# A change to a kernel

A Trainium2 kernel in Tile. Each change is traced through the code before it is run; then its result is given, and at the end why.

## The inputs

From the reference program:

~~~python
D_MODEL = 1024
BATCH = 1
SEQ = 256
DEPTH = 2
GRID_W = 64
CTX_LEN = 256
EPS = 1e-6
N_MOD = 6
F_GROUPS = 4
F_GROUP_DIM = 64
F_WIDTH = F_GROUPS * F_GROUP_DIM
NA_HEADS = 8
NA_HEAD_DIM = 64
NA_WIDTH = NA_HEADS * NA_HEAD_DIM
WIN_H = 8
WIN_W = 16
Q_BLOCK = 16
KEY_SPAN = Q_BLOCK + WIN_W
CONV_GROUPS = 4
CONV_GROUP_DIM = 64
CONV_WIDTH = CONV_GROUPS * CONV_GROUP_DIM
CONV_K = 3
N_BRANCH = 3
Q_OFF = F_WIDTH
K_OFF = Q_OFF + NA_WIDTH
V_OFF = K_OFF + NA_WIDTH
U_OFF = V_OFF + NA_WIDTH
B_OFF = U_OFF + CONV_WIDTH
C_OFF = B_OFF + CONV_WIDTH
G_OFF = C_OFF + CONV_WIDTH
PROJ_WIDTH = G_OFF + N_BRANCH * D_MODEL
SPLITS = (Q_OFF, K_OFF, V_OFF, U_OFF, B_OFF, C_OFF, G_OFF)
D_FF = 2816
N_EXPERTS = 8
TOP_K = 2
D_FF_EXPERT = 3584
N_DENSE = (DEPTH + 1) // 2
N_MOE = DEPTH // 2
kernel_name = "hybrid_fnet_natten_shortconv_moe_dit"
_drawn_inputs = setup_inputs
def setup_inputs(seed: int = 0) -> dict:
    key = jax.random.key(seed)
    ks = jax.random.split(key, 24)
    f32 = jnp.float32
    D = D_MODEL
    def nrm(k, shape, scale):
        return jax.random.normal(k, shape, f32) * scale
    return {
        "x": nrm(ks[0], (BATCH, SEQ, D), 1.0),
        "c": nrm(ks[1], (BATCH, D), 1.0),
        "ctx": nrm(ks[2], (BATCH, CTX_LEN, D), 1.0),
        "c_ctx": nrm(ks[3], (D,), 1.0),
        "norm1_g": 1.0 + nrm(ks[4], (DEPTH, D), 0.1),
        "norm2_g": 1.0 + nrm(ks[5], (DEPTH, D), 0.1),
        "w_ada": nrm(ks[6], (DEPTH, D, N_MOD * D), 0.5 * D ** -0.5),
        "b_ada": nrm(ks[7], (DEPTH, N_MOD * D), 0.01),
        "w_in": nrm(ks[8], (DEPTH, D, PROJ_WIDTH), D ** -0.5),
        "conv_w": nrm(ks[9], (DEPTH, CONV_K, CONV_WIDTH), CONV_K ** -0.5),
        "na_rpb": nrm(ks[10], (DEPTH, NA_HEADS, 2 * WIN_H - 1, 2 * WIN_W - 1), 0.1),
        "w_fourier": nrm(ks[11], (DEPTH, F_WIDTH, D), F_WIDTH ** -0.5),
        "w_na": nrm(ks[12], (DEPTH, NA_WIDTH, D), NA_WIDTH ** -0.5),
        "w_conv_out": nrm(ks[13], (DEPTH, CONV_WIDTH, D), CONV_WIDTH ** -0.5),
        "w_out": nrm(ks[14], (DEPTH, D, D), D ** -0.5),
        "ffn_w_gate": nrm(ks[15], (N_DENSE, D, D_FF), D ** -0.5),
        "ffn_w_up": nrm(ks[16], (N_DENSE, D, D_FF), D ** -0.5),
        "ffn_w_down": nrm(ks[17], (N_DENSE, D_FF, D), D_FF ** -0.5),
        "moe_router": nrm(ks[18], (N_MOE, D, N_EXPERTS), D ** -0.5),
        "moe_w_gate": nrm(ks[19], (N_MOE, N_EXPERTS, D, D_FF_EXPERT), D ** -0.5),
        "moe_w_up": nrm(ks[20], (N_MOE, N_EXPERTS, D, D_FF_EXPERT), D ** -0.5),
        "moe_w_down": nrm(ks[21], (N_MOE, N_EXPERTS, D_FF_EXPERT, D), D_FF_EXPERT ** -0.5),
        "final_g": 1.0 + nrm(ks[22], (D,), 0.1),
    }
def setup_inputs(seed=0):
    import zlib
    import numpy as np
    out = dict(_drawn_inputs(seed))
    spreads = {}
    factors = {}
    for name, (base, spread) in spreads.items():
        noise = np.random.default_rng([zlib.crc32(name.encode()), seed]).standard_normal(out[name].shape)
        drawn = base * np.exp(spread * noise) if base else spread * noise
        out[name] = jnp.asarray(drawn.astype(out[name].dtype))
    for name, factor in factors.items():
        out[name] = (out[name] * factor).astype(out[name].dtype)
    return out
~~~

## The kernel

This version passes the check below. Parts that the changes do not touch are left out, as marked.

~~~python
from contextlib import ExitStack
import numpy as np
import concourse.bass as bass
import concourse.tile as tile
from concourse import mybir
F32 = mybir.dt.float32
F32R = mybir.dt.float32r
I32 = mybir.dt.int32
U32 = mybir.dt.uint32
AF = mybir.ActivationFunctionType
ALU = mybir.AluOpType
AX = mybir.AxisListType
PE, ACT, DVE = mybir.EngineType.PE, mybir.EngineType.Activation, mybir.EngineType.DVE
TAIL = (PE, ACT)
CHAIN = {PE, DVE}
P = 128
D = 1024
KD = 8
S = 256
T = 512
L = 2
GW = 64
EPS = 1e-6
FF = 22
FF_GROUPS = ((0, 8), (8, 8), (16, 6))
NE = 8
FE = 7
NEG = -1e30
RING = 12
SCRATCH = 2048
HALVES = 5
SIDE = (0, 2, 2, 2, 2, 2, 3, 3)
SPLITS = (6, 9, 11, 13, 14, 14, 16, 16)
LAG = ((), (), (0, 1), (2,), (3, 4), (5,), (6,), (7,))
START = (("a0", 0), ("a0", 1), ("v", 0), ("a0", 2), ("a0", 3), ("qk", 2), ("a0", 4), ("a0", 5), ("v", 1), ("a0", 6), ("a0", 7), ("qk", 3))
DENSE = (("q1 k1", "f0", "f1", "A0 A1", "q2", "k2", "u0", "u1", "q3", "k3", "B0 B1", "c0", "c1", "b0", "b1", "", ""),
         ("f0", "f1 u0", "u1 q2", "k2", "A0 q3", "k3", "B0 c0", "c1 b0", "b1"))
EARLY = (("cc", (KD, 2)), ("sel2", (2,)), ("g1", (L, KD)), ("bada", (L, 48)), ("ident", (P,)))
LATER = (("g2", (L, KD)), ("gf", (KD,)), ("convw", (L, 2, 3)), ("tri", (P,)), ("iot", (P,)),
         ("router", (KD, 32)), ("sel8", (NE,)))
FOURIER = (("cd", (S,)), ("cl", (2, S)), ("nsl", (2, S)))
class Stream:
    def __init__(self, net, plan, ahead, parts, aside=0):
        self.aside = aside
        self.net, self.plan, self.ahead, self.parts = net, plan, ahead, parts
        self.units = [(i, j) for i, (_, _, nu, _, _) in enumerate(plan) for j in range(nu)]
        self.loaded, self.raws, self.halves = 0, {}, 0
        self.at, self.made, self.count, self.ready = 0, 0, 0, {}
        self.alive, self.kept, self.used = [], {}, []
        self.hold = len(self.units)
    def load(self, upto):
        nc = self.net.nc
        while self.loaded < min(upto, len(self.plan)):
            _, src, _, n, pool = self.plan[self.loaded]
            if pool is None:
                if self.halves == HALVES:
                    return
                self.halves += 1
            eng = nc.gpsimd if self.loaded < self.aside else nc.sync
            if pool is None:
                t = self.net.halves()
                for j in range(2):
                    eng.dma_start(t[j], src[:, j * D:(j + 1) * D])
            else:
                t = pool.tile([P, 2048], F32, tag="raw", name="raw")
# ... lines 66 to 68 left out
    def upto(self, n=None):
        self.hold = len(self.units) if n is None else n
        self.make()
    def make(self):
        net = self.net
        while self.made < self.hold:
            i, j = self.units[self.made]
            key, _, nu, n, _ = self.plan[i]
            whole = key[0] in ("a0", "at")
            if not whole and len(self.alive) == len(self.parts) or self.made > self.at + 8:
                return
            self.load(i + self.ahead)
            if i not in self.raws:
                return
            raw = self.raws[i]
            if whole:
                self.ready[self.made] = raw
            else:
                m = n // nu
                wh, wl = self.parts[self.count % len(self.parts)]
                h = wh.tile([P, 1024], F32R, tag="wh", name="wh")
                lo = wl.tile([P, 1024], F32R, tag="wl", name="wl")
                net.split(h[:, :m], lo[:, :m], raw[:, j * m:(j + 1) * m])
                self.ready[self.made] = (h, lo)
                self.alive.append(self.made)
                self.count += 1
            if j == nu - 1:
                del self.raws[i]
            self.made += 1
    def next(self, *key, keep=False):
        i, _ = self.units[self.at]
        assert self.plan[i][0] == key, (self.plan[i][0], key)
        self.free()
        u = self.ready.pop(self.at)
        self.halves -= self.plan[i][4] is None
        if keep:
            self.kept[id(u)] = self.at
        else:
            self.used = [self.at]
        self.at += 1
        return u
    def free(self, *units):
        for x in self.used + [self.kept.pop(id(u)) for u in units]:
            if x in self.alive:
                self.alive.remove(x)
        self.used = []
        self.make()
class Net:
    def __init__(self, nc, tc, es, a):
        self.nc, self.tc, self.a = nc, tc, a
        pool = lambda name, bufs=1, **kw: es.enter_context(tc.tile_pool(name=name, bufs=bufs, **kw))
        self.cst = pool("cst")
        self.wraw = pool("wraw", 3)
        self.wh = pool("wh", 4)
        self.wl = pool("wl", 4)
        self.ps = pool("ps", 8, space=bass.MemoryType.PSUM)
        self.tmp = pool("tmp", 2)
    def bank(self):
        return self.ps.tile([P, 512], F32, tag="ps", name="ps")
    def t2(self, dt=F32):
        return self.tmp.tile([P, T], dt, tag="t2", name="t2", bufs=5)
    def act(self, out, x, func, **kw):
        self.last = self.nc.scalar.activation(out, x, func, **kw).ins
    def after_last(self, inst):
        self.tc.add_manual_dep(inst.ins, self.last.name,
                               mybir.DependencyInfo(mybir.DependencyClass.NoSync, mybir.DependencyReason.DATA),
                               reason="table")
    def table(self, func):
        self.after_last(self.nc.scalar.preload_act_table(func))
    def split(self, h, lo, src):
        self.nc.scalar.copy(h, src)
        self.nc.vector.tensor_sub(lo, src, h.bitcast(F32))
    def mm3(self, ps, wh, wl, xh, xl, start, stop):
        nc = self.nc
        nc.tensor.matmul(ps, wh, xh, start=start, stop=False)
        nc.tensor.matmul(ps, wh, xl, start=False, stop=False)
        nc.tensor.matmul(ps, wl, xh, start=False, stop=stop)
    def unit_mm(self, todo, x, n0, n1, k0=0, nk=KD, ks=None):
        xh, xl = x
        for k in range(nk) if ks is None else ks:
            c = slice((k0 + k) * P, (k0 + k + 1) * P)
            for ps, (h, lo) in todo:
                self.mm3(ps[:, n0:n1], h[:, c], lo[:, c], xh(k)[:, n0:n1], xl(k)[:, n0:n1], k == 0, k == nk - 1)
def pairs(pool, n, name, dt, w=T, bufs=None):
    ts = [pool.tile([P, 2, w], dt, tag=f"w{w}", name=f"{name}{i}", bufs=bufs) for i in range((n + 1) // 2)]
    return lambda k: ts[k // 2][:, k % 2]
def side(l):
    if l == 0:
        blocks = iter(range(16, 48, 2))
        return [[(next(blocks), 2) for _ in range(n)] for n in SIDE]
    return [[(2 * i, 2 if i < 8 else 1)] for i in range(24)]
def make_plan(a, net):
    plan = []
    add = lambda key, src, nu=2, n=2048: plan.append((key, src, nu, n, None if key[0] == "a0" else net.wraw))
    def mixing(l, side):
        w = a["w_in"][l]
        if l == 0:
            for n, i in START:
                if n == "a0":
                    add((n, i), a["w_a0"][i], 1)
                else:
                    add((n, l), w[i])
        else:
            for n, i in (("qk", 2), ("qk", 3), ("v", 0), ("v", 1)):
                add((n, l), w[i])
        order = (("f", 6), ("qk", 4), ("u", 7), ("qk", 5), ("c", 9), ("b", 8))
        for i in (0, 1, 2, 3, 4, 5) if l == 0 else (0, 2, 1, 3, 4, 5):
            n, j = order[i]
            add((n, l), w[j])
        for m in range(KD):
            add(("gb", l), a["w_gb"][l, 2 * m])
            add(("gb", l), a["w_gb"][l, 2 * m + 1])
            for b, _ in side[m] if side else ():
                add(("at", l, b), a["w_at"][l, b // 2], 1)
        for g in range(4):
            add(("out", l), a["w_out"][l, g])
    mixing(0, side(0))
    side1 = side(1)
    for f0, nf in FF_GROUPS:
        for f in range(f0, f0 + nf):
            add(("gu",), a["w_gu"][f])
            for m, _ in side1[f]:
                add(("at", 1, m), a["w_at"][1, m // 2], 1)
        for g in range(4):
            n = 2 * nf * P
            add(("dn",), a["w_dn"][g, :, f0 * P * 2:f0 * P * 2 + n], 2, n)
            if f0 + nf == FF:
                for m, _ in side1[FF + g] if g < 2 else ():
                    add(("at", 1, m), a["w_at"][1, m // 2], 1)
    mixing(1, [])
    return plan
def expert_plan(a, pools):
    plan, n = [], 0
    steps = [(e, f) for e in range(NE) for f in range(FE)]
    for i in range(len(steps) + 1):
        srcs = []
        if i < len(steps):
            e, f = steps[i]
            srcs += [(("g", e, f), a["moe_g"][e, f, hf]) for hf in range(2)]
            srcs += [(("u", e, f), a["moe_u"][e, f, hf]) for hf in range(2)]
        if i > 0:
            e, f = steps[i - 1]
            srcs += [(("d", e, f), a["moe_d"][e, f, hf]) for hf in range(2)]
        for key, src in srcs:
            plan.append((key, src, 2, 2048, pools[n % len(pools)]))
            n += 1
    return plan
def build(nc, tc, a, out):
    with ExitStack() as es:
        net = Net(nc, tc, es, a)
        cst, tmp = net.cst, net.tmp
        st = Stream(net, make_plan(a, net), 3, [(net.wh, net.wl)] * 4)
        def packed(name, parts, pool, eng):
            sizes = [int(np.prod(sh)) for _, sh in parts]
            t = pool.tile([P, sum(sizes)], F32, name=name)
            eng.dma_start(t, a[name])
            views, o = [], 0
            for (_, sh), n in zip(parts, sizes):
# ... lines 227 to 229 left out
                if len(sh) == 3:
                    v = v.rearrange("p (a b c) -> p a b c", a=sh[0], b=sh[1])
                views.append(v)
                o += n
            return views
        cc, sel2, g1, bada, ident = packed("early", EARLY, cst, nc.scalar)
        first = ExitStack()
        ctx = first.enter_context(tc.tile_pool(name="ctx", bufs=1, reuse_waits="tile"))
        res = [p.tile([P, KD, S], F32, name=f"res{s}") for s, p in enumerate((cst, ctx))]
        def load_x(s):
            for k in range(0, KD, 4):
                nc.sync.dma_start(res[s][:, k:k + 4], a["xT"][:, s, k:k + 4])
        ones = cst.tile([P, P], F32, name="ones")
        nc.vector.memset(ones, 1.0)
        eps = cst.tile([P, 1], F32, name="eps")
        nc.vector.memset(eps, EPS)
        cs = ctx.tile([P, KD, 32], F32, name="cs")
        nc.vector.memset(cs, 0.0)
        net.act(cs[:, :, 0:2], cc, AF.Silu)
        net.table(AF.Sqrt)
        mods = [cst.tile([P, 48, 2], F32, name=f"mod{l}") for l in range(L)]
        sc0 = cst.tile([P, KD, 2], F32, name="sc0")
        def mod_first(k):
            w = st.next("a0", k)
            pm = net.bank()
            for kk in range(KD):
                q = kk % 4
                nc.tensor.matmul(pm[32 * q:32 * q + 32, :S], cs[:, kk, :], w[kk // 4][:, q * S:(q + 1) * S],
                                 start=kk < 4, stop=kk >= 4)
            row = net.t2()
            nc.scalar.copy(row[:, :S], pm[:, :S])
            return pm, row
        def mod_first_end(k, pm, row):
            pt = pm[:, S:S + 4].rearrange("p (a b) -> p a b", a=2)
            for j in range(2):
                nc.tensor.matmul(pt[:, j], row[:, j * P:(j + 1) * P], sel2, start=True, stop=True)
            nc.vector.tensor_tensor(mods[0][:, k:k + KD + 1:KD], pt,
                                    bada[:, 0, k:k + KD + 1:KD, None].to_broadcast([P, 2, 2]), op=ALU.add)
            nc.vector.scalar_tensor_tensor(sc0[:, k], mods[0][:, KD + k], 1.0,
                                           g1[:, 0, k:k + 1].to_broadcast([P, 2]), op0=ALU.add, op1=ALU.mult)
        def mod_blocks(l, m, ns, csb, junk):
            w = st.next("at", l, m)
            for j in range(2):
                for s in range(ns):
                    nc.vector.tensor_tensor_reduce(junk, w[:, j * D:(j + 1) * D], csb[s], 1.0,
                                                   bada[:, l, m + j:m + j + 1], ALU.mult, ALU.add,
                                                   mods[l][:, m + j, s:s + 1])
        def scales(l, which, g, ns=2):
            t = cst.tile([P, KD, 2], F32, name=f"sc{l}{which}")
            nc.vector.scalar_tensor_tensor(
                t[:, :, :ns], mods[l][:, (3 * which + 1) * KD:(3 * which + 2) * KD, :ns], 1.0,
                g[:, l, :, None].to_broadcast([P, KD, ns]), op0=ALU.add, op1=ALU.mult)
            return t
        acc = cst.tile([P, T], F32, name="acc")
        LAT, CTX, ALL = (0, S), (S, T), (0, T)
        lastsq = {}
        def square(k, cols):
            c = slice(*cols)
            sq = net.t2() if k else acc
            for c0 in range(cols[0], cols[1], S):
                nc.scalar.activation(sq[:, c0:c0 + S], res[c0 // S][:, k], AF.Square)
                lastsq[c0, c0 + S] = sq
            if 0 < k < KD - 1:
                nc.vector.tensor_add(acc[:, c], acc[:, c], sq[:, c])
        def rms(cols):
            pm = net.bank()
            n = (cols[1] - cols[0]) // P
            for t in range(n):
                c0 = cols[0] + t * P
                for x in (acc, lastsq[c0 // S * S, c0 // S * S + S]):
                    nc.tensor.matmul(pm[:, t:t + 1], x[:, c0:c0 + P], ones[:, 0:1], start=x is acc, stop=x is not acc)
            return root(pm[:, 0:n])
        def root(sums):
            rt = tmp.tile([P, 4], F32, tag="rt", name="rt", bufs=2)[:, :sums.shape[-1]]
            net.act(rt, sums, AF.Sqrt, bias=eps, scale=1.0 / D)
            nc.vector.reciprocal(rt, rt)
            return rt
        def spread(rt):
            n = rt.shape[-1]
            pm = net.bank()
            for t in range(n):
                nc.tensor.matmul(pm[:, t * P:(t + 1) * P], rt[:, t:t + 1].to_broadcast([P, P]), ident,
                                 start=True, stop=True)
            return pm[:, :n * P]
        R = {}
        def rstd(cols):
            R[cols[0]] = spread(rms(cols))
        def norm_chunk(l, which, sc, hx, k, *parts):
            t = net.t2()
            todo = [(cols[0] // S, slice(*cols), *(x(k)[:, cols[0]:cols[1]] for x in hx),
                     mods[l][:, 3 * which * KD + k, cols[0] // S:cols[0] // S + 1]) for cols in parts]
            with tc.high_priority() if k < 3 and LAT in parts else ExitStack():
                for s, c, _, _, _ in todo:
                    nc.vector.scalar_tensor_tensor(t[:, c], res[s][:, k], sc[:, k, s:s + 1], R[s * S],
                                                   op0=ALU.mult, op1=ALU.mult)
                for _, c, hh, _, sh in todo:
                    net.act(hh, t[:, c], AF.Identity, bias=sh)
                for _, c, hh, hl, sh in todo:
                    nc.vector.scalar_tensor_tensor(hl, t[:, c], sh, hh.bitcast(F32), op0=ALU.add, op1=ALU.subtract)
        def gated_add(l, which, m, pm, cols):
            for s in range(cols[0] // S, cols[1] // S):
                c = slice(s * S, s * S + S)
                nc.vector.scalar_tensor_tensor(
                    res[s][:, m], pm[:, c], mods[l][:, (3 * which + 2) * KD + m, s:s + 1], res[s][:, m],
                    op0=ALU.mult, op1=ALU.add)
        def project_out(l, which, unit, x, nk, m, cols, last, between=None):
            pm = net.bank()
            half = nk // 2
            net.unit_mm([(pm, unit)], x, cols[0], cols[1], 0, nk, range(half))
            if between:
                between()
            net.unit_mm([(pm, unit)], x, cols[0], cols[1], 0, nk, range(half, nk))
            gated_add(l, which, m, pm, cols)
            if last:
                square(m, cols)
        def into_norm(l, which, key, x, nk, m0):
            us = [st.next(*key, keep=True) for _ in range(2)]
            for j in range(2):
                project_out(l, which, us[j], x, nk, m0 + j, LAT, True)
            project_out(l, which, us[0], x, nk, m0, CTX, True)
            st.free(us[0])
            with tc.high_priority():
                rt = rms(LAT)
            def between():
                with tc.high_priority():
                    R[0] = spread(rt)
            project_out(l, which, us[1], x, nk, m0 + 1, CTX, True, between)
            st.free(us[1])
        later = []
        def mixing(act, den, to_gates, gate, own, l, wide, beside=None):
            last = l == L - 1
            nq = S if last else T
            streams = (0,) if last else (0, 1)
            hx = pairs(to_gates, KD, "hh", F32R), pairs(to_gates, KD, "hl", F32R)
            v = pairs(act, 4, "v", F32, T, wide)
            def project(unit, n):
                pm = net.bank()
                net.unit_mm([(pm, unit)], hx, 0, n)
                return pm
            def values(pv, unit, kk, i, ts=range(4)):
                (h, lo), k, c = unit, 2 * kk + i, slice(i * 512, i * 512 + 512)
                for t in ts:
                    r = slice(t * P, t * P + P)
                    net.mm3(pv[t], hx[0](k)[:, r], hx[1](k)[:, r], h[:, c], lo[:, c], k == 0, k == KD - 1)
            qs, ks = {}, {}
            def queries(c, pm):
                for j in range(2):
                    q = qs[2 * c + j] = den.tile([P, 2, nq], F32R, tag="q", name="q", bufs=4)
                    own, other = (slice(64 * x, 64 * x + 64) for x in (j, 1 - j))
                    near = c < 1 + l
                    for o in (own, other)[:1 + near]:
                        nc.scalar.mul(q[o, 0], pm[own, :nq], 0.125)
                    for o in (own, other)[:1 + near]:
                        nc.vector.scalar_tensor_tensor(q[o, 1], pm[own, :nq], 0.125, q[own, 0].bitcast(F32),
                                                       op0=ALU.mult, op1=ALU.subtract)
                    if not near:
                        nc.gpsimd.dma_start(q[other], q[own])
            def keys(c, pm):
                for j in range(2):
                    k = ks[2 * c + j] = den.tile([P, T], F32R, tag="k", name="k", bufs=4)
                    own, other = (slice(64 * x, 64 * x + 64) for x in (j, 1 - j))
                    nc.scalar.copy(k[own], pm[own])
                    nc.vector.tensor_sub(k[other], pm[own], k[own].bitcast(F32))
            def job_q(c):
                queries(c, project(st.next("qk", l), nq))
            def job_k(c):
                keys(c, project(st.next("qk", l), T))
            def job_f(c):
                nc.scalar.copy(zf[:, c, :nq], project(st.next("f", l), nq)[:, :nq])
            def job_u(c):
                nc.scalar.copy(zu[:, c, :nq], project(st.next("u", l), nq)[:, :nq])
            def job_c(c):
                pm = project(st.next("c", l), nq)
                u, x, w = zu[:, c], cx[:, c], later[2][:, l, c]
                nc.vector.tensor_mul(u[:, :nq], u[:, :nq], pm[:, :nq])
                nc.scalar.mul(x[:, :nq], u[:, :nq], w[:, 1:2])
                for s in streams:
                    b = s * S
                    nc.vector.scalar_tensor_tensor(x[:, b + 1:b + S], u[:, b:b + S - 1], w[:, 0:1],
                                                   x[:, b + 1:b + S], op0=ALU.mult, op1=ALU.add)
                    nc.vector.scalar_tensor_tensor(x[:, b:b + S - 1], u[:, b + 1:b + S], w[:, 2:3],
                                                   x[:, b:b + S - 1], op0=ALU.mult, op1=ALU.add)
            def job_b(c):
                pm = project(st.next("b", l), nq)
                x = cx[:, c, :nq]
                nc.vector.tensor_mul(x, x, pm[:, :nq])
                net.split(ych(c)[:, :nq], ycl(c)[:, :nq], x)
            gates = []
            def job_gate():
                pm = project(st.next("gb", l), nq)
                g = gate.tile([P, nq], F32, tag="g", name="g", bufs=3)
                net.act(g, pm[:, :nq], AF.Sigmoid)
                gates.append(g)
            abs_ = {}
            four = []
            def fourier_a(s):
                cd = four[0]
                ab = abs_[s] = act.tile([P, 2, 512], F32, tag="w512", name="ab", bufs=wide)
                for t in range(2):
                    pm = net.bank()
                    for c in range(2):
                        nc.tensor.matmul(pm[:, c * S:(c + 1) * S], zf[:, c, s * S + t * P:s * S + t * P + P],
                                         cd, start=True, stop=True)
                    nc.scalar.copy(ab[:, t], pm)
            def fourier_b(s):
                ab, (_, cl, nsl) = abs_[s], four
                pm = net.bank()
                for c in range(2):
                    for t in range(2):
                        nc.tensor.matmul(pm[:, c * S:(c + 1) * S], ab[:, t, c * S:c * S + P], cl[:, t],
                                         start=t == 0, stop=False)
                        nc.tensor.matmul(pm[:, c * S:(c + 1) * S], ab[:, t, c * S + P:c * S + 2 * P], nsl[:, t],
                                         start=False, stop=t == 1)
                for c in range(2):
                    net.split(yfh(c)[:, s * S:s * S + S], yfl(c)[:, s * S:s * S + S], pm[:, c * S:(c + 1) * S])
            prob, pts = {}, {}
            def scores(c, s, j):
                nk = T if s == 0 else S
                k0 = T - nk
                if s == 0:
                    bias = den.tile([P, 2, S], F32, tag="bias", name="bias", bufs=2)
# ... lines 451 to 457 left out
                for qt in range(2):
# ... lines 459 to 461 left out
                    m = tmp.tile([P, 4], F32, tag="sm", name="sm", bufs=6)
# ... lines 463 to 469 left out
            def turned(c, s, j):
                n = (T if s == 0 else S) // P
                pt = pts[c, s, j] = act.tile([P, 4, S], F32, tag="w512", name="pt", bufs=wide)
                for qt in range(2):
                    p = prob[c, s, j][qt]
                    tr = net.bank()
                    for i in range(n):
                        nc.tensor.transpose(tr[:, i * P:(i + 1) * P], p[:, i * P:(i + 1) * P], ident)
                    cp = nc.scalar.copy if qt == 0 else nc.vector.tensor_copy
                    cp(pt[:, :n, qt * P:(qt + 1) * P], tr[:, :n * P].rearrange("p (a b) -> p a b", b=P))
            def weighted(c, s):
                nk = T if s == 0 else S
                k0 = (T - nk) // P
                po = net.bank()
                for i in range(nk // P):
                    for j in range(2):
                        nc.tensor.matmul(po[64 * j:64 * j + 64, :S],
                                         v(k0 + i)[:, (2 * c + j) * 64:(2 * c + j) * 64 + 64],
                                         pts[c, s, j][:, i, :], start=i == 0, stop=i == nk // P - 1)
                net.split(ah(c)[:, s * S:s * S + S], al(c)[:, s * S:s * S + S], po[:, :S])
            if l == 0:
                keep = act.tile([P, 2, T], F32, tag="w512", name="keep", bufs=wide)
                def squares(s, k):
                    sq = sqs[s, k] = act.tile([P, 4, S], F32, tag="w512", name="sq", bufs=wide)
                    nc.scalar.activation(sq, res[s][:, k:k + 4], AF.Square)
                    for i in (2, 1) if k else (2,):
                        nc.vector.tensor_add(sq[:, :i], sq[:, :i], sq[:, i:2 * i])
                def sums(s, k):
                    if k == 0:
                        pr[s] = [net.bank() for _ in range(2)]
                    for t in range(2):
                        for i in range(1 if k else 2):
                            nc.tensor.matmul(pr[s][t][:, 0:1], sqs[s, k][:, i, t * P:(t + 1) * P], ones[:, 0:1],
                                             start=k == i == 0, stop=k > 0)
                def first_root(s):
                    rt = tmp.tile([P, 4], F32, tag="rt", name="rt", bufs=2)[:, :2]
                    for t in range(2):
                        net.act(rt[:, t:t + 1], pr[s][t][:, 0:1], AF.Sqrt, bias=eps, scale=1.0 / D)
                    nc.vector.reciprocal(rt, rt)
                    return rt
                def first_spread(s, rt):
                    r = R[s * S] = keep[:, 0, s * S:s * S + S]
                    nc.scalar.copy(r, spread(rt))
# ... lines 513 to 515 left out
                def take(key, n=2):
                    return [st.next(key, l, keep=True) for _ in range(n)]
                with tc.manual_schedule(engines={PE, ACT, DVE}):
                    st.upto(2)
# ... lines 520 to 567 left out
                c0 = 1
            else:
                qk = [st.next("qk", l, keep=True) for _ in range(4)]
                pb = [net.bank() for _ in range(4)]
                todo = list(zip(pb, qk))
# ... lines 573 to 589 left out
                for kk in range(4):
                    u = st.next("v", l)
                    for i in range(2):
                        values(pv, u, kk, i)
# ... lines 594 to 599 left out
            zf, zu, cx = (act.tile([P, 2, nq], F32, tag=f"w{nq}", name=n) for n in ("zf", "zu", "cx"))
            yfh, yfl = pairs(to_gates, 2, "yfh", F32R, nq), pairs(to_gates, 2, "yfl", F32R, nq)
            ych, ycl = pairs(to_gates, 2, "ych", F32R, nq), pairs(to_gates, 2, "ycl", F32R, nq)
            ah, al = pairs(to_gates, 4, "ah", F32R, nq), pairs(to_gates, 4, "al", F32R, nq)
            dense = iter(DENSE[l])
            jobs = {"q": job_q, "k": job_k, "f": job_f, "u": job_u, "c": job_c, "b": job_b,
                    "A": fourier_a, "B": fourier_b}
            def run():
                for w in next(dense).split():
                    jobs[w[0]](int(w[1]))
            run()
            prev = None
            for g in [(c, s, j) for c in range(4) for s in streams for j in range(2)]:
# ... lines 613 to 615 left out
                run()
                if prev and prev[2] == 1:
                    weighted(prev[0], prev[1])
                prev = g
# ... lines 620 to 625 left out
            if l == 0:
                csb = [den.tile([P, 2, nq], F32, tag="q", name="csb", bufs=4).rearrange("p a b -> p (a b)")
                       for _ in range(2)]
                junk = den.tile([P, D], mybir.dt.bfloat16, tag="k", name="junk", bufs=4)
                for x in range(2):
                    nc.gpsimd.dma_start(csb[x], a["cb"][:, x])
            for m in range(KD):
                for _ in range(len(gates), 3):
                    job_gate()
                br = st.next("gb", l)
                for i in (0, 2, 1):
                    x, k0, nk = branches[i]
                    pm = net.bank()
# ... lines 639 to 643 left out
                net.split(mh(m), ml(m), g)
                gates.clear()
                if l == 0:
                    if m == 0:
                        for x in range(2):
                            net.act(csb[x], csb[x], AF.Silu)
                    for b, ns in side(0)[m]:
                        mod_blocks(0, b, ns, csb, junk)
                if beside:
                    beside(m)
            return mh, ml
        def mixed(l, x, between=None):
            if l == 0:
                net.table(AF.Sqrt)
                for m in range(KD - 2):
                    project_out(l, 0, st.next("out", l), x, KD, m, ALL, True)
                into_norm(l, 0, ("out", l), x, KD, KD - 2)
            else:
                for m in range(KD):
                    project_out(l, 0, st.next("out", l), x, KD, m, LAT, True)
                    if m:
                        between(m - 1)
                between(KD - 1)
        def ffn(act, csb, junk, l):
            side1 = side(1)
            sc = scales(l, 1, later[0])
            hx = pairs(act, KD, "hh", F32R), pairs(act, KD, "hl", F32R)
            for f0, nf in FF_GROUPS:
                ih, il = pairs(act, nf, "ih", F32R), pairs(act, nf, "il", F32R)
                for f in range(f0, f0 + nf):
                    pg, pu = net.bank(), net.bank()
                    if f == 0:
                        ug, uu = [st.next("gu", keep=True) for _ in range(2)]
                        for i, cols in enumerate((LAT, CTX)):
                            for k in range(KD):
                                norm_chunk(l, 1, sc, hx, k, cols)
                                net.unit_mm([(pg, ug), (pu, uu)], hx, *cols, ks=(k,))
                                if cols == LAT and k == 2:
                                    rstd(CTX)
                                if cols == CTX and k == 3:
                                    net.table(AF.Silu)
                        st.free(ug, uu)
                    else:
                        net.unit_mm([(pg, st.next("gu"))], hx, 0, T)
                        net.unit_mm([(pu, st.next("gu"))], hx, 0, T)
                    sg = net.t2()
                    net.act(sg, pg, AF.Silu)
                    if f == 0:
                        for x in csb:
                            net.after_last(nc.scalar.activation(x, x, AF.Silu))
                    if f == FF - 1:
                        net.table(AF.Sqrt)
                    nc.vector.tensor_mul(sg, sg, pu)
                    net.split(ih(f - f0), il(f - f0), sg)
                    for m, ns in side1[f]:
                        mod_blocks(1, m, ns, csb, junk)
                end = f0 + nf == FF
                for m in range(KD - 2 if end else KD):
                    project_out(l, 1, st.next("dn"), (ih, il), nf, m, ALL, end)
                    if end and m in (1, 3):
                        for b, ns in side1[FF + m // 2]:
                            mod_blocks(1, b, ns, csb, junk)
                if end:
                    into_norm(l, 1, ("dn",), (ih, il), nf, KD - 2)
        with tc.tile_pool(name="den", bufs=1) as den, tc.tile_pool(name="act", bufs=22) as act:
            net.halves = lambda: [act.tile([P, 2, T], F32, tag=f"w{T}", name="a0").rearrange("p a b -> p (a b)")
                                  for _ in range(2)]
            st.load(1)
            for s in range(2):
                load_x(s)
            mixed(0, mixing(act, den, act, den, act, 0, 22))
        g2, gf, convw, tri, iot, router, sel8 = later
        late = lambda **kw: tc.tile_pool(reuse_waits="tile", **kw)
        with late(name="adm", bufs=1) as adm, late(name="ffn", bufs=24) as act:
            csb = adm.tile([P, 2, D], F32, name="csb")
            nc.gpsimd.dma_start(csb, a["cb"])
            junk = adm.tile([P, D], mybir.dt.bfloat16, name="junk")
            ffn(act, [csb[:, s] for s in range(2)], junk, 0)
        route_pool = es.enter_context(late(name="route", bufs=1, side="right"))
        route = Route(net, route_pool, res[0], mods[1], router, ident, ones, eps)
        with late(name="own", bufs=8, side="right") as own:
            with late(name="den1", bufs=1) as den, late(name="act1", bufs=3) as act, late(name="tog", bufs=8) as tog:
                x = mixing(act, den, tog, tog, own, 1, 6, route.shifts)
            first.close()
            more = lambda **kw: es.enter_context(late(**kw))
            ring = [more(name=f"ring{i}", bufs=1) for i in range(RING)]
            pre = more(name="pre", bufs=1)
            pools = ring + [net.wraw] * 3
            parts = [(net.wh, net.wl)] * 4
# ... lines 733 to 738 left out
        class Sums:
            def __init__(self):
                net.table(AF.Sqrt)
                self.banks = [net.bank() for _ in range(2)]
            def square(self, k):
                if k % 2 == 0:
                    self.sq = net.t2()
                sq = self.sq[:, k % 2 * S:k % 2 * S + S]
                nc.scalar.activation(sq, res[0][:, k], AF.Square)
                for t in range(2):
                    nc.tensor.matmul(self.banks[t][:, 0:1], sq[:, t * P:(t + 1) * P], ones[:, 0:1],
                                     start=k == 0, stop=k == KD - 1)
            def finish(self):
                rt = mo.tile([P, 2], F32, tag="frt", name="frt")
                for t in range(2):
                    nc.scalar.activation(rt[:, t:t + 1], self.banks[t][:, 0:1], AF.Sqrt, bias=eps, scale=1.0 / D)
                nc.vector.reciprocal(rt, rt)
                rb = spread(rt)
                o = pre.tile([P, KD, S], F32, tag="y", name="o")
                for k in range(0, KD, 2):
                    for j in range(2):
                        nc.vector.scalar_tensor_tensor(o[:, k + j], res[0][:, k + j], gf[:, k + j:k + j + 1], rb,
                                                       op0=ALU.mult, op1=ALU.mult)
                    nc.sync.dma_start(out[:, k:k + 2], o[:, k:k + 2])
# ... lines 763 to 766 left out
class Route:
    def __init__(self, net, pool, res, mods, router, ident, ones, eps):
        self.net, self.pool, self.res, self.mods, self.router = net, pool, res, mods, router
        self.ident, self.ones, self.eps = ident, ones, eps
        self.bias = pool.tile([P, NE], F32, name="bias")
    def shifts(self, k):
        net, nc = self.net, self.net.nc
        if k == 0:
            self.pb = net.bank()
        t = net.t2()[:, :P]
        nc.vector.tensor_scalar(t, self.ones, self.mods[:, 3 * KD + k, 0:1], None, op0=ALU.mult)
        nc.tensor.matmul(self.pb[:, :NE], t, self.router[:, k, :NE], start=k == 0, stop=k == KD - 1)
        if k == KD - 1:
            nc.vector.tensor_copy(self.bias, self.pb[:, :NE])
    def start(self, pre, sc):
        self.sc = sc
        self.x = pre.tile([P, KD, S], F32, tag="y", name="x")
    def chunk(self, k):
        net, nc = self.net, self.net.nc
# ... lines 786 to 799 left out
def experts(net, pre, mo, res, mods, route, rt, ident, ones, tri, iot, sel8):
    nc = net.nc
    rows = [pre.tile([P, 2, D], F32R, name=n) for n in ("rh", "rl")]
    def split_rows(q):
        for t in range(2):
            h, lo = (x[:, t, q * 512:(q + 1) * 512] for x in rows)
            nc.scalar.activation(h, route.rows[t][q], AF.Copy, scale=rt[:, t:t + 1])
            nc.vector.scalar_tensor_tensor(lo, route.rows[t][q], rt[:, t:t + 1], h.bitcast(F32),
                                           op0=ALU.mult, op1=ALU.subtract)
    xs = [mo.tile([P, KD, S], F32R, name=n) for n in ("xh", "xl")]
    def choose(e, base):
        of = mo.tile([P, 2, 2, P], F32R, tag="of", name="of")
        for i in range(2):
            for t in range(2):
                p = pos[:, t, e + i:e + i + 1]
                if base:
                    pb = mo.tile([P, 1], F32, tag="pb", name="pb", bufs=4)
                    nc.vector.tensor_scalar(pb, p, -float(base), None, op0=ALU.add)
                    p = pb
                nc.vector.tensor_scalar(of[:, t, i], iot, p, sel[:, t, e + i:e + i + 1],
                                        op0=ALU.is_equal, op1=ALU.mult)
        return of
    with net.tc.manual_schedule(engines=CHAIN):
        part = net.t2()
# ... lines 824 to 827 left out
        lg = mo.tile([P, 2, NE], F32, name="lg")
# ... lines 829 to 831 left out
        top = mo.tile([P, 2, 8], F32, name="top")
        idx = mo.tile([P, 2, 8], U32, name="idx")
        idf = mo.tile([P, 2, 8], F32, name="idf")
        m1 = mo.tile([P, 2, NE], F32, name="m1")
        sel = mo.tile([P, 2, NE], F32, name="sel")
# ... lines 837 to 851 left out
        pos = mo.tile([P, 2, NE], F32, name="pos")
# ... lines 853 to 855 left out
    def rest():
        w = mo.tile([P, 4, 2], F32, name="tw")
# ... lines 858 to 871 left out
        m = mo.tile([P, 1], F32, name="m")
        nc.vector.tensor_reduce(m, pc[:, :NE], axis=AX.X, op=ALU.max)
        nc.vector.tensor_copy(most, m)
    gate = mo.tile([P, 2, NE], F32, name="gate")
    most = mo.tile([P, 1], I32, name="most")
# ... lines 877 to 893 left out
    def prepare_end(e, of):
        of = of[:, :, e % 2].bitcast(F32)
        pm = net.bank()
        for t in range(2):
            nc.tensor.transpose(pm[:, t * P:(t + 1) * P], of[:, t], ident)
        for t in range(2):
            nc.tensor.matmul(pm[:, 2 * P:2 * P + 1], of[:, t], gate[:, t, e:e + 1], start=t == 0, stop=t == 1)
        oht = mo.tile([P, S], F32R, tag="oht", name="oht", bufs=2)
        nc.vector.tensor_copy(oht, pm[:, :S])
        gs = mo.tile([P, 1], F32, tag="gs", name="gs", bufs=2)
        nc.vector.tensor_copy(gs, pm[:, 2 * P:2 * P + 1])
        return oht, gs
    def run(st, base, Sums):
        steps = [(e, f) for e in range(NE) for f in range(FE)]
        py, sg, parts, ends = {}, {}, {}, {}
# ... lines 909 to 926 left out
        def turn(e, f):
            pt = net.bank()
            for j in range(4):
                nc.tensor.transpose(pt[:, j * P:(j + 1) * P], sg[e, f][:, j * P:(j + 1) * P], ident)
            ih, il = net.t2(F32R), net.t2(F32R)
            net.split(ih, il, pt)
            parts[e, f] = ih, il
# ... lines 934 to 949 left out
        def scatter(e, n):
            if n == 0:
                y[e] = pre.tile([P, 2, D], F32R, tag="y", name="y")
            (yh, yl), (_, gs) = (y[e][:, 0], y[e][:, 1]), ends[e]
            m = 256 if e == NE - 1 else 512
            for i in range(0, 512, m):
                c, src = slice(n * 512 + i, n * 512 + i + m), py[e][n][:, i:i + m]
                nc.scalar.activation(yh[:, c], src, AF.Copy, scale=gs)
                nc.vector.scalar_tensor_tensor(yl[:, c], src, gs, yh[:, c].bitcast(F32),
                                               op0=ALU.mult, op1=ALU.subtract)
        def add(e, n):
            oht, _ = ends[e]
            for q in (2 * n, 2 * n + 1):
                pm = net.bank()
                for j in range(2):
                    c = slice((2 * q + j) * P, (2 * q + j + 1) * P)
                    o = pm[:, j * S:(j + 1) * S]
                    nc.tensor.matmul(o, y[e][:, 0, c], oht, start=True, stop=False)
                    nc.tensor.matmul(o, y[e][:, 1, c], oht, start=False, stop=True)
                for j in range(2):
                    k = 2 * q + j
                    nc.vector.scalar_tensor_tensor(
                        res[:, k], pm[:, j * S:(j + 1) * S], mods[:, 5 * KD + k, 0:1], res[:, k],
                        op0=ALU.mult, op1=ALU.add)
# ... lines 974 to 1006 left out
def layout(i):
# ... lines 1008 to 1022 left out
    def units(w):
        k = w.shape[0] // P
        return w.reshape(k, P, -1, P).transpose(2, 1, 0, 3).reshape(-1, P, k * P)
    def paired(u):
        return c(u.reshape(-1, 2, P, u.shape[-1]).transpose(0, 2, 1, 3).reshape(-1, P, 2 * u.shape[-1]))
# ... lines 1028 to 1071 left out
    a["sel8"] = np.tile(np.eye(32, NE, dtype=f), (4, 1))
    a["tri"] = np.triu(np.ones((P, P), f), 1)
    a["iot"] = np.tile(np.arange(P, dtype=f), (P, 1))
# ... lines 1075 to 1077 left out
def kernel(**inputs):
# ... lines 1079 to 1083 left out
    for name, x in layout(inputs).items():
        arrays[f"in_{name}"] = x
        aps[name] = nc.dram_tensor(f"in_{name}", x.shape, mybir.dt.from_np(x.dtype), kind="ExternalInput").ap()
    out = nc.dram_tensor("out_0", (P, KD, S), F32, kind="ExternalOutput").ap()
# ... lines 1088 to 1093 left out
~~~

## The check

Each version is built for the chip and then run in the instruction-level simulator with its race detector on. The run must end, and the outputs must be finite and agree with the reference within bounds. A version can fail by a data race, a semaphore race, a deadlock, NaN or inf, wrong values, a read of memory that it has not written, or a refusal by the build. The simulator fills memory that was never written with NaN and refuses most reads of bytes that still belong to an earlier tile. Tile gives a tile its slot at its first write; tiles of one tag take their slots in the order in which the code first writes them, while other ready work may be reordered; a deadlock over slots is found when the kernel is built.

## Change 1, to the kernel above

~~~diff
--- before.py
+++ after.py
@@ -29,7 +29,7 @@
 RING = 12
 SCRATCH = 2048
 HALVES = 5
-SIDE = (0, 2, 2, 2, 2, 2, 3, 3)
+SIDE = ((0, 2, 2, 2, 2, 2, 2, 2), (1, 1, 0, 0))
 SPLITS = (6, 9, 11, 13, 14, 14, 16, 16)
 LAG = ((), (), (0, 1), (2,), (3, 4), (5,), (6,), (7,))
 START = (("a0", 0), ("a0", 1), ("v", 0), ("a0", 2), ("a0", 3), ("qk", 2), ("a0", 4), ("a0", 5), ("v", 1), ("a0", 6), ("a0", 7), ("qk", 3))
@@ -152,15 +152,20 @@
 def pairs(pool, n, name, dt, w=T, bufs=None):
     ts = [pool.tile([P, 2, w], dt, tag=f"w{w}", name=f"{name}{i}", bufs=bufs) for i in range((n + 1) // 2)]
     return lambda k: ts[k // 2][:, k % 2]
-def side(l):
-    if l == 0:
-        blocks = iter(range(16, 48, 2))
-        return [[(next(blocks), 2) for _ in range(n)] for n in SIDE]
-    return [[(2 * i, 2 if i < 8 else 1)] for i in range(24)]
+def sides():
+    first = iter([(0, b, 2) for b in range(16, 48, 2)])
+    merge, out = ([[next(first) for _ in range(n)] for n in x] for x in SIDE)
+    ffn = [[(1, 2 * i, 2 if i < 8 else 1)] for i in range(24)]
+    for i, x in enumerate(first):
+        ffn[3 * i + 2].append(x)
+    return merge, out, ffn
 def make_plan(a, net):
     plan = []
     add = lambda key, src, nu=2, n=2048: plan.append((key, src, nu, n, None if key[0] == "a0" else net.wraw))
-    def mixing(l, side):
+    def more(pieces):
+        for l, b, _ in pieces:
+            add(("at", l, b), a["w_at"][l, b // 2], 1)
+    def mixing(l, merge, out):
         w = a["w_in"][l]
         if l == 0:
             for n, i in START:
@@ -178,24 +183,22 @@
         for m in range(KD):
             add(("gb", l), a["w_gb"][l, 2 * m])
             add(("gb", l), a["w_gb"][l, 2 * m + 1])
-            for b, _ in side[m] if side else ():
-                add(("at", l, b), a["w_at"][l, b // 2], 1)
+            more(merge[m])
         for g in range(4):
             add(("out", l), a["w_out"][l, g])
-    mixing(0, side(0))
-    side1 = side(1)
+            more(out[g])
+    merge, out, side = sides()
+    mixing(0, merge, out)
     for f0, nf in FF_GROUPS:
         for f in range(f0, f0 + nf):
             add(("gu",), a["w_gu"][f])
-            for m, _ in side1[f]:
-                add(("at", 1, m), a["w_at"][1, m // 2], 1)
+            more(side[f])
         for g in range(4):
             n = 2 * nf * P
             add(("dn",), a["w_dn"][g, :, f0 * P * 2:f0 * P * 2 + n], 2, n)
-            if f0 + nf == FF:
-                for m, _ in side1[FF + g] if g < 2 else ():
-                    add(("at", 1, m), a["w_at"][1, m // 2], 1)
-    mixing(1, [])
+            if f0 + nf == FF and g < 2:
+                more(side[FF + g])
+    mixing(1, [[]] * KD, [[]] * 4)
     return plan
 def expert_plan(a, pools):
     plan, n = [], 0
@@ -267,7 +270,8 @@
                                     bada[:, 0, k:k + KD + 1:KD, None].to_broadcast([P, 2, 2]), op=ALU.add)
             nc.vector.scalar_tensor_tensor(sc0[:, k], mods[0][:, KD + k], 1.0,
                                            g1[:, 0, k:k + 1].to_broadcast([P, 2]), op0=ALU.add, op1=ALU.mult)
-        def mod_blocks(l, m, ns, csb, junk):
+        def mod_blocks(l, m, ns):
+            csb, junk = net.csb
             w = st.next("at", l, m)
             for j in range(2):
                 for s in range(ns):
@@ -629,6 +633,7 @@
                 junk = den.tile([P, D], mybir.dt.bfloat16, tag="k", name="junk", bufs=4)
                 for x in range(2):
                     nc.gpsimd.dma_start(csb[x], a["cb"][:, x])
+                net.csb = csb, junk
             for m in range(KD):
                 for _ in range(len(gates), 3):
                     job_gate()
@@ -647,8 +652,8 @@
                     if m == 0:
                         for x in range(2):
                             net.act(csb[x], csb[x], AF.Silu)
-                    for b, ns in side(0)[m]:
-                        mod_blocks(0, b, ns, csb, junk)
+                    for x in sides()[0][m]:
+                        mod_blocks(*x)
                 if beside:
                     beside(m)
             return mh, ml
@@ -657,6 +662,9 @@
                 net.table(AF.Sqrt)
                 for m in range(KD - 2):
                     project_out(l, 0, st.next("out", l), x, KD, m, ALL, True)
+                    if m % 2:
+                        for y in sides()[1][m // 2]:
+                            mod_blocks(*y)
                 into_norm(l, 0, ("out", l), x, KD, KD - 2)
             else:
                 for m in range(KD):
@@ -664,8 +672,8 @@
                     if m:
                         between(m - 1)
                 between(KD - 1)
-        def ffn(act, csb, junk, l):
-            side1 = side(1)
+        def ffn(act, l):
+            side = sides()[2]
             sc = scales(l, 1, later[0])
             hx = pairs(act, KD, "hh", F32R), pairs(act, KD, "hl", F32R)
             for f0, nf in FF_GROUPS:
@@ -689,20 +697,20 @@
                     sg = net.t2()
                     net.act(sg, pg, AF.Silu)
                     if f == 0:
-                        for x in csb:
+                        for x in net.csb[0]:
                             net.after_last(nc.scalar.activation(x, x, AF.Silu))
                     if f == FF - 1:
                         net.table(AF.Sqrt)
                     nc.vector.tensor_mul(sg, sg, pu)
                     net.split(ih(f - f0), il(f - f0), sg)
-                    for m, ns in side1[f]:
-                        mod_blocks(1, m, ns, csb, junk)
+                    for x in side[f]:
+                        mod_blocks(*x)
                 end = f0 + nf == FF
                 for m in range(KD - 2 if end else KD):
                     project_out(l, 1, st.next("dn"), (ih, il), nf, m, ALL, end)
                     if end and m in (1, 3):
-                        for b, ns in side1[FF + m // 2]:
-                            mod_blocks(1, b, ns, csb, junk)
+                        for x in side[FF + m // 2]:
+                            mod_blocks(*x)
                 if end:
                     into_norm(l, 1, ("dn",), (ih, il), nf, KD - 2)
         with tc.tile_pool(name="den", bufs=1) as den, tc.tile_pool(name="act", bufs=22) as act:
@@ -718,7 +726,8 @@
             csb = adm.tile([P, 2, D], F32, name="csb")
             nc.gpsimd.dma_start(csb, a["cb"])
             junk = adm.tile([P, D], mybir.dt.bfloat16, name="junk")
-            ffn(act, [csb[:, s] for s in range(2)], junk, 0)
+            net.csb = [csb[:, s] for s in range(2)], junk
+            ffn(act, 0)
         route_pool = es.enter_context(late(name="route", bufs=1, side="right"))
         route = Route(net, route_pool, res[0], mods[1], router, ident, ones, eps)
         with late(name="own", bufs=8, side="right") as own:
~~~

### Trace

1. The diff in order.
 - `SIDE` becomes a pair of tuples, one for the merge loop and one for the out projection.
 - `side(l)` becomes `sides()`, giving merge, out and ffn lists of (layer, block, streams).
 - `make_plan` gains `more(pieces)`; `mixing` takes `merge, out` and puts pieces after each out load. These are `wraw` tiles, tag "raw", 3 slots.
 - `mod_blocks` takes `csb, junk` from `net.csb`.
 - `net.csb` is set in `mixing` for layer 0 (den tags "q" and "k") and again before `ffn` (pool adm).
 - The merge loop, `mixed` and `ffn` now call `mod_blocks(*x)`.

2. Does `sides()` run out of blocks or leave some out? `range(16, 48, 2)` gives 16 pieces. The merge tuple sums to 0+7*2 = 14 and the out tuple to 2, so 16 in all. The tuple unpacking drives the generator to its end, merge before out, so no `next(first)` meets an empty iterator. Merge gets 16, 18, ..., 42, and out gets [[44], [46], [], []]. `enumerate(first)` then finds nothing, so the ffn list is the old one: 24 entries, (1, 2i, 2) for i < 8 and (1, 2i, 1) after. The old `SIDE` also summed to 16. Counts close.

3. Does the plan match the order of `st.next`? The assert in `next` compares keys exactly. Merge: for each m come two "gb" loads of two units each, then `more(merge[m])`. The code takes three gate units and one branch unit for each m, then loops over `sides()[0][m]`. The gate prefetch is `range(len(gates), 3)`, and `gates.clear()` empties it before the pieces; the branch-loop lines in between are partly left out and unchanged. Piece (0, 16, 2) becomes `mod_blocks(0, 16, 2)`, which asks for ("at", 0, 16); `more` added ("at", 0, 16). First trip m=0: none on either side. m=1: 16 and 18. m=7: 40 and 42. These agree.

4. Out projection: the plan is out0 (2 units), at44, out1, at46, out2, out3. The code: m=0 and m=1 take out0's two units; m=1 is odd, so `sides()[1][0]` asks for 44. m=2, 3 take out1, and then `sides()[1][1]` asks for 46. m=4, 5 take out2, with an empty list at index 2. `into_norm` takes out3's two units. Every key agrees, and no piece is pending when `into_norm` calls `next(..., keep=True)`.

5. FFN: `more(side[f])` comes after ("gu",), and the code consumes `side[f]` after both gate and up units. The tail: g=0 adds side[22] and g=1 side[23]; the code uses `FF + m // 2` at m=1 and m=3, which is 22 and 23. Layer 1: `[[]] * KD` and `[[]] * 4` add nothing, and the layer-1 branch of `mixed` has no `mod_blocks`. Agreed.

6. Are any modulation columns now read before they are written? Old code had all of 16..47 done in merge. Now 44..47 move into `mixed`. Readers: `gated_add(0, 0, m, ...)` reads 16+m, at most 23, written at merge m=1 and m=2. `norm_chunk` with which=1 reads 24+k, 24..31, and `scales(0, 1)` reads 32..39; 32..38 pieces lie within the first 12 pieces, so by merge m=6. Columns 40..47 are the FFN gates, `(3*1+2)*8+m`, first read by `project_out(l, 1, ...)` in ffn, issued after all of `mixed`. Column 44 is written at m=1 of `mixed` and read at m=4 of the ffn. All reads follow writes in program order, and Tile orders them by semaphores.

7. Are the bytes of `csb` and `junk` still live in `mixed`? `csb` holds two "q" slots of den, `junk` a "k" slot. The call `mixed(0, mixing(act, den, ...))` sits inside the `with` on den, so the pool is still open. After `csb`, does anything first-write a new "q" or "k" tile? Printed requests are in `queries` and `keys`, whose jobs end in the attention loop; gates use tag "g". `mixed` requests only banks and `t2` tiles. The slots are therefore not handed on. The new reads make the release of those tiles later, as release depends on all accessors, and adm and ffn with `reuse_waits="tile"` wait on them.

8. Is the content correct? `net.act(csb[x], csb[x], AF.Silu)` runs at merge m=0, before the first `mod_blocks`. `net.csb = csb, junk` binds the same view objects, so the out pieces read the silu'd values. Before ffn, `net.csb = [csb[:, s] ...], junk` parses as a pair; `net.csb[0]` is the list the f==0 loop applies Silu to, followed by `side[0]`. Each view is [P, 1024], matching `w[:, j*D:(j+1)*D]`. The layer-0 pieces never use the adm copy, since none remain there.

9. Could the `raw` ring deadlock? Three slots, with `load(i + 3)` on making piece i. Around the new place the raw order is at42, out0, at44, out1, at46, out2, out3, gu0. Making at44 loads through at46, into a free slot such as out0's, whose splits have been issued. Making out1 loads out2, which needs a free slot, such as at44's; its reader `mod_blocks(0, 44, 2)` may be issued later. Does that reader need out2? As inputs it needs only at44's own DMA, `csb`, and `bada`; its write of `junk` follows the earlier pieces' writes, which need only earlier loads. So the out2 DMA simply waits on DVE.

10. Likewise gu0 waits for a free slot, such as at46's. at46's reads come after m=3, which needs out1 units: made earlier from an earlier raw slot. out2's splits need `wh`/`wl` parts freed by out0 matmuls, not gu0. DMAs queued behind gu0 on sync are later loads, none required by at46. There is no cycle. `whole` pieces never enter `alive`, so the four parts are still counted right; `free` checks membership for the at index in `used`.

11. Engines: the added DVE instructions sit between `square` work and the next `project_out`. They are `tensor_tensor_reduce`, all in SBUF with whole 128 partitions, so all inputs start in quadrant 0 and the Trainium skill's hang between Vector instructions does not apply. No PSUM bank is involved. The scalar table is untouched, as no ACT function is added beside the Sqrt table.

12. Names: is `x` clobbered in `mixed`? The loop there uses `y`, so `into_norm(..., x, ...)` still gets (mh, ml). In `ffn`, `x` is not a parameter; in the merge loop `x` is rebound by `branches[i]` before each use. `out` and `more` in `make_plan` are local to it. No printed use of the old `side(...)` function remains; `side="right"` is a keyword.

13. Weighing: no fault was found, and pool sizes do not grow. The riskiest new access is the late read of `csb` and the at44/at46 raw tiles in the out projection; the open den pool and the matching `more(out[g])` order close it. The forecast is a pass.

Verdict before the run: it passes the check (chance of passing: 95 in 100).

### Result

The version passed the check.

## Why change 1 passed

A near version read memory that it had not written, or went out of bounds:

~~~text
RuntimeError: Attempt to read data for sbuf tensor mod0_88 (id: 12) accessed memory that's uninitialized
~~~

From that version to this one:

~~~diff
--- before.py
+++ after.py
@@ -30,5 +30,5 @@
 SCRATCH = 2048
 HALVES = 5
-SIDE = ((0, 1, 2, 1, 1, 1, 1, 2), (1, 1, 1, 0))
+SIDE = ((0, 2, 2, 2, 2, 2, 2, 2), (1, 1, 0, 0))
 SPLITS = (6, 9, 11, 13, 14, 14, 16, 16)
 LAG = ((), (), (0, 1), (2,), (3, 4), (5,), (6,), (7,))
~~~

The easiest place to break was the time at which the columns of `mods[0]` are written. `sides()` hands the pieces from `range(16, 48, 2)` to merge, then to the out projection, and `for i, x in enumerate(first)` leaves the rest to the FFN at `ffn[3 * i + 2]`. `gated_add(0, 1, m, ...)` reads column 40+m, first at the end of group `(0, 8)`, after f=7, for all m from 0 to 7.

With `SIDE = ((0, 2, 2, 2, 2, 2, 2, 2), (1, 1, 0, 0))` merge takes 14 pieces and the out projection 2, so all 16 are done before the FFN: columns 44 to 47 are written after m=1 and m=3 of `mixed`.

The near version has 9 and 3, so pieces 40, 42, 44 and 46 fall to f=2, 5, 8 and 11. Only 40 to 43 exist when the first group's down projection runs; at m=4 column 44 is read before its piece at f=8. The message names `mod0_88` as uninitialized but not the column or instruction, so that pair is likely. The rule, that memory never written must as a rule not be read, comes from the message and the stated check; the ordering comes from the code.

On a chip. No chip run of this version is shown, and a pass in the simulator leaves that open.

The trace in hindsight. The forecast was right. Step 6 decided it: columns 40..47 are the FFN gates, and all are written before `ffn`. Step 2 supplied the count of 14 and 2 with nothing left for the FFN list.

Step 7 is false in one detail: "`mixed` requests only banks and `t2` tiles". `into_norm` calls `rms`, and `root` also requests a `tmp` tile of tag "rt". None of these is a "q" or "k" tile of `den`, so the conclusion stands.

The pass settles the doubts over the raw ring in steps 9 and 10, since a deadlock over slots is found when the kernel is built, and in the simulator those over the late use of `csb`. Steps 3, 7 and 9 touch partly left-out code: the branch loop, the attention loop and `load`.

To carry over. When precomputed columns are redistributed among loop stages, list each column's first reader and check that its piece is written earlier, above all where the first of several FFN groups already reads every gate column.
